# A change to a kernel

A Trainium2 kernel in raw Bass. Each change is traced through the code before it is run; then its result is given, and at the end why.

## The inputs

From the reference program:

~~~python
D_MODEL = 1024
BATCH = 1
SEQ = 1024
DEPTH = 1
D_MIX = D_MODEL
D_A = D_MIX // 2
D_B = D_MIX - D_A
HEAD_DIM = 64
N_GROUPS_A = D_A // HEAD_DIM
N_GROUPS_B = D_B // HEAD_DIM
K_SHORT = 3
K_CONFORMER = 31
K_FFN = 3
D_FF = 2816
D_IN = 3 * D_A + 2 * D_B
RMS_EPS = 1e-6
LN_EPS = 1e-5
DEPTH_2 = 2
N_A = DEPTH_2 // 2
N_B = DEPTH_2 - N_A
EXPAND = 2
A_WIDTH = EXPAND * D_MODEL
POOL_WINDOWS = (2, 4, 8, 16)
N_POOL_GROUPS = len(POOL_WINDOWS)
GROUP_WIDTH = A_WIDTH // N_POOL_GROUPS
N_HEADS = D_MODEL // HEAD_DIM
N_KV_HEADS = max(1, N_HEADS // 8)
GQA_GROUPS = N_HEADS // N_KV_HEADS
B_WIDTH = N_HEADS * HEAD_DIM
WINDOW = 128
BLOCK = 128
N_BUCKETS = 32
MAX_DISTANCE = 128
EPS = 1e-6
NEG_INF = -1e30
_drawn_inputs = setup_inputs
def setup_inputs(seed=0):
    out = dict(first_inputs(seed))
    for name, value in second_inputs(seed + 1).items():
        if name != "x":
            out[name + "_2"] = value
    return out
def setup_inputs(seed=0):
    import zlib
    import numpy as np
    out = dict(_drawn_inputs(seed))
    spreads = {}
    factors = {'conv_b_b': 4.085,
     'ln_b_b': 7.492,
     'norm_g_2': 4.152,
     'ada_b_2': 3.799,
     'a_scale_2': 3.038,
     'kv_norm_g_2': 8.0,
     'kv_ada_b_2': 8.0,
     'b_sinks_2': 64.0,
     'rel_bias_2': 3.25}
    for name, (base, spread) in spreads.items():
        noise = np.random.default_rng([zlib.crc32(name.encode()), seed]).standard_normal(out[name].shape)
        drawn = base * np.exp(spread * noise) if base else spread * noise
        out[name] = __import__('jax').numpy.asarray(drawn.astype(out[name].dtype))
    for name, factor in factors.items():
        out[name] = (out[name] * factor).astype(out[name].dtype)
    return out
~~~

## The kernel

This version passes the check below. Parts that the changes do not touch are left out, as marked.

~~~python
import math
from contextlib import ExitStack
import concourse.bass as bass
from concourse import mybir
P = 128
D = 1024
S = 1024
HALF = S // 2
KT = D // P
DM = 512
MT = DM // P
DFF = 2816
# ... lines 13 to 16 left out
HEADS, HD = 16, 64
BLOCK = 128
NB = S // BLOCK
# ... lines 20 to 36 left out
SLAB_PLACE = [2 * p + h for p in PAIR_PLACES for h in (0, 1)]
# ... lines 38 to 51 left out
def slab_ends():
    ends, t = [], 0
    def products(slabs, crossed=True):
        nonlocal t
        for n in range(slabs):
            ends.append(t + ((3 + n) if crossed else 2 * (n + 1)))
        t += 2 * slabs
# ... lines 59 to 62 left out
    for _ in range(4):
        products(2)
    products(12, False)
    for _ in range(4):
        down()
    products(2)
    for _ in range(FFN_LOOPS - 1):
        products(2), products(2), down()
    products(2), products(2), products(2, False), down(), down()
    for _ in range(GROUPS):
        products(2), products(2, False), products(2, False)
        ends.extend([t + 4, t + 4 + 4 + 16 + 4])
        t += 4
        products(2, False)
# ... lines 77 to 81 left out
    products(2), products(2)
    products(6, False)
    for n in (0, 0, 1, 0, 1, 0):
        down() if n else products(2, False)
# ... lines 86 to 88 left out
def refill_after(g, per=0, times=1):
    need = []
    for i in range(times):
        at = g + (per[0] * i if per else 0)
        older = [o for o in range(at) if SLAB_PLACE[o] == SLAB_PLACE[at]]
        need.append((SLAB_END[older[-1]] if older else 0) - (per[1] * i if per else 0))
# ... lines 95 to 100 left out
def build(nc, x_in, vec_in, slab_in, ada_in, c_in, rel_in, sink_in, row_scratch, skew_scratch, out):
# ... lines 102 to 104 left out
    with root:
        def sb(scope, name, shape, dt=f32):
            return scope.enter_context(nc.sbuf_tensor(name, shape, dt))
        def sem(name):
            return root.enter_context(nc.semaphore(name))
# ... lines 110 to 125 left out
        X = sb(root, "stream", [P, KT, S])
        HH = sb(root, "norm_hi", [P, KT, S], f32r)
        HL = sb(root, "norm_lo", [P, KT, S], f32r)
        WH = [sb(root, f"w_hi{n}", [P, 1024], f32r) for n in range(6)]
        WL = [sb(root, f"w_lo{n}", [P, 1024], f32r) for n in range(6)]
# ... lines 131 to 137 left out
        with ExitStack() as s:
            FYH = sb(s, "ffn_y_hi", [P, 3, S], f32r)
            FYL = sb(s, "ffn_y_lo", [P, 3, S], f32r)
            ADA = sb(s, "ada_raw", [P, 6, 1024])
            c_act = sb(s, "c_act", [P, D])
            SUM_PLAIN = ADA[:, 5, :]
        with ExitStack() as s:
# ... lines 145 to 149 left out
            T = [sb(s, f"temp{n}", [P, 1044]) for n in range(3)]
        with ExitStack() as s:
            Q = sb(s, "q_then_o", [P, KT, S])
            KD = [sb(s, f"keys{n}", [P, S]) for n in range(2)]
            with ExitStack() as s2:
                BIAS = sb(s2, "bias", [P, 8, 2 * BLOCK])
                PB = [sb(s2, f"probs{n}", [P, 4, 2 * BLOCK + 1]) for n in range(4)]
# ... lines 157 to 160 left out
        V = [w[:, :].rearrange("p (b c) -> p b c", b=NB) for w in (WH[0], WL[0])]
        PT = [w[:, :].rearrange("p (k h q) -> p k (h q)", k=2, h=4) for w in (WH[1], WL[1])]
        VT = ZR[0]
        psum = root.enter_context(nc.psum_tensor("psum", [P, 8, 512], f32))
        bank = [psum[:, n, :] for n in range(8)]
        ACC = psum[:, 6:8, :].rearrange("p a b -> p (a b)")
        vec_ready = sem("vec_ready")
        x_ready = [sem(f"x_ready{n}") for n in range(8)]
        rel_ready, sink_ready = sem("rel_ready"), sem("sink_ready")
        setup_done = sem("setup_done")
        distance_blank, distance_done, rows_out, skew_out = (
            sem(n) for n in ("distance_blank", "distance_done", "rows_out", "skew_out"))
        bias_ready = [sem(f"bias_ready{n}") for n in range(4)]
        raw_ready = [sem(f"raw_ready{n}") for n in range(2)]
        keys_ready = sem("keys_ready")
        w_hi_done, slab_ready = sem("w_hi_done"), sem("slab_ready")
        tiles = sem("tiles")
        act_read, dve_read = sem("act_read"), sem("dve_read")
        dve_step = sem("dve_step")
        plain_hi, plain_lo, first_scaled, first_gate = (
            sem(n) for n in ("plain_hi", "plain_lo", "first_scaled", "first_gate"))
        tap_made, tap_added = sem("tap_made"), sem("tap_added")
        square_done, sum_done, stat_done, root_done, rstd_done = (
            sem(n) for n in ("square_done", "sum_done", "stat_done", "root_done", "rstd_done"))
        table_loaded = sem("table_loaded")
        squared_gain, rooted_gain = sem("squared_gain"), sem("rooted_gain")
        spread_done, rstd_copied = sem("spread_done"), sem("rstd_copied")
        ln_pre, ln_spread = sem("ln_pre"), sem("ln_spread")
        norm_done, hi_done, lo_done = sem("norm_done"), sem("hi_done"), sem("lo_done")
        pool_shifted, pool_low = sem("pool_shifted"), sem("pool_low")
        stream_normed, pool_normed, stream_gained = sem("stream_normed"), sem("pool_normed"), sem("stream_gained")
        glu_done, conv_done = sem("glu_done"), sem("conv_done")
        prod_done, my_done, my_hi, my_lo = sem("prod_done"), sem("my_done"), sem("my_hi"), sem("my_lo")
        ln_sum, ln_centred, ln_square, ln_added, ln_var, ln_root, ln_rstd, ln_scaled, ln_silu = (
            sem(n) for n in ("ln_sum", "ln_centred", "ln_square", "ln_added", "ln_var", "ln_root", "ln_rstd",
                             "ln_scaled", "ln_silu"))
        f_conv, f_silu, f_mul, f_hi, f_lo = (sem(n) for n in ("f_conv", "f_silu", "f_mul", "f_hi", "f_lo"))
        c_loaded, c_ready, ada_loaded, ada_summed, ada_read = (
            sem(n) for n in ("c_loaded", "c_ready", "ada_loaded", "ada_summed", "ada_read"))
        gains_done = sem("gains_done")
        p_done, p_hi, p_lo, gy_hi, gy_lo = (sem(n) for n in ("p_done", "p_hi", "p_lo", "gy_hi", "gy_lo"))
        v_turned, v_hi, v_split, ident_zero, ident_done = (
            sem(n) for n in ("v_turned", "v_hi", "v_split", "ident_zero", "ident_done"))
        scored, top_done, exp_done, inv_done, normed, turned, turned_hi, turned_split, mixed, o_read = (
            sem(n) for n in ("scored", "top_done", "exp_done", "inv_done", "normed", "turned",
                             "turned_hi", "turned_split", "mixed", "o_read"))
        sink_negated, sink_set, az_ready = sem("sink_negated"), sem("sink_set"), sem("az_ready")
        az_done, ay_hi, ay_lo, out_done = sem("az_done"), sem("ay_hi"), sem("ay_lo"), sem("out_done")
        def hs(half):
            return slice(HALF * half, HALF * half + HALF)
        def body(t, half=None):
            return t[:, 16:16 + S] if half is None else t[:, 16 + HALF * half:16 + HALF * half + HALF]
        def v(name, n=0):
            return vec[:, VEC[name] + n:VEC[name] + n + 1]
        MIX, FFN, FIN1, POOL, KV, ATT, FIN2 = range(7)
        SUMS_BEFORE = {MIX: 0, FFN: 1, POOL: 2, FIN1: 3, KV: 4, FIN2: 5}
        STATS_BEFORE = {MIX: 0, FFN: 1, POOL: 2, FIN1: 3, KV: 4, FIN2: 5}
# ... lines 218 to 227 left out
        def chunks(u, chunk=0):
            return sum(2 - first_chunk(w) for w in range(u)) + max(0, chunk - first_chunk(u))
# ... lines 230 to 234 left out
            return sum(APPLIED_BEFORE[o] + i <= APPLIED_BEFORE[n] + m for o, i in POOL_LOWS)
        def dve_lows(n, m):
            return APPLIED_BEFORE[n] + m + 1 - pool_lows(n, m)
        def piece(n, m):
            if (n, m) in POOL_LOWS:
                at = HALF * (pool_lows(n, m) % 2)
                if n in (KV, ATT):
# ... lines 242 to 247 stand in the diff
            return 2 * STATS_BEFORE[n] + half + 1
        def gain(n, k):
            if n == MIX:
                return v("mix_g", k)
            if n == FFN:
                return v("ffn_g", k)
            if n == FIN1:
# ... lines 255 to 266 left out
        def _(sp):
# ... lines 268 to 288 left out
            for n in range(2):
                if n:
                    sp.wait_ge(keys_ready, 16)
                keys = slab_in[ATT_SLAB + n, :, :].rearrange("p (k c) -> p k c", k=KT)[:, :, HD * n:HD * n + HD]
                sp.dma_start(RAW[0][:, :].rearrange("p (k c) -> p k c", k=KT)[:, :, HD * n:HD * n + HD], keys
# ... lines 294 to 308 left out
        def _(gp):
            gp.wait_ge(setup_done, 1)
            def split(g, at, place, refill):
# ... lines 312 to 314 left out
                nc.gpsimd.tensor_tensor(WH[place][:, :], RAW[at % 2][:, :], zero[:, :].to_broadcast([P, 1024]),
                                        ALU.add).then_inc(w_hi_done, 1)
                lower(g, at, place)
            def lower(g, at, place):
                gp.wait_ge(w_hi_done, g + 1)
                nc.gpsimd.tensor_tensor(WL[place][:, :], RAW[at % 2][:, :], WH[place][:, :].bitcast(f32),
                                        ALU.subtract).then_inc(slab_ready, 1)
# ... lines 322 to 327 left out
            def piece_low(n, m):
                half, k = divmod(m, 8)
                src = piece(n, m)
                gp.wait_ge(hi_done, APPLIED_BEFORE[n] + m + 1)
                if shift(n, k) is not None:
                    nc.gpsimd.tensor_tensor(src, src, shift(n, k).to_broadcast([P, HALF]), ALU.add).then_inc(pool_shifted, 1)
                    gp.wait_ge(pool_shifted, pool_lows(n, m) - pool_lows(FFN, 15))
                nc.gpsimd.tensor_tensor(HL[:, k, hs(half)], src, HH[:, k, hs(half)].bitcast(f32), ALU.subtract
                                        ).then_inc(pool_low, 1)
            def sums(n, free=None, first=0, last=16):
# ... lines 338 to 340 left out
                for m in range(first, last):
                    half, k = divmod(m, 8)
                    dst = sum_place(n, half)
# ... lines 344 to 348 left out
                    nc.gpsimd.tensor_tensor(dst, squares(n, m - 1) if k == 1 else dst, squares(n, m), ALU.add
# ... lines 350 to 358 left out
            for n in range(1, BLOCK + 1):
                if n == BLOCK or bucket_of(n) != bucket_of(first):
                    b = bucket_of(first)
                    last = nc.gpsimd.tensor_copy(by_distance[:, 2 * BLOCK - n:2 * BLOCK - first],
# ... lines 363 to 383 left out
            for j in range(MT):
# ... lines 385 to 388 left out
                for n in range(2):
                    gp.wait_ge(tap_made, 3 * j + n + 2)
                    nc.gpsimd.tensor_tensor(body(T[0]), body(T[0]), body(T[1]), ALU.add).then_inc(tap_added, 1)
# ... lines 392 to 401 left out
                for half in range(2):
                    gp.wait_ge(my_hi, 2 * j + half + 1)
                    nc.gpsimd.tensor_tensor(MYL[j // 2][:, j % 2, hs(half)], body(T[0], half),
                                            MYH[j // 2][:, j % 2, hs(half)].bitcast(f32), ALU.subtract).then_inc(my_lo, 1)
            for half in range(2):
                dst = body(T[2], half)
                for j in range(1, MT):
# ... lines 409 to 411 left out
                    nc.gpsimd.tensor_tensor(dst, body(UB[3], 0) if j == 1 else dst, body(UB[3], j % 2), ALU.add
# ... lines 413 to 457 left out
            nc.gpsimd.tensor_tensor(sinks[:, :], zero[:, :].to_broadcast([P, HEADS]), sinks[:, :], ALU.subtract
                                    ).then_inc(sink_negated, 1)
            gp.wait_ge(sink_negated, 1)
            def set_sinks(u):
                heads = sinks[:, 8 * (u // 16) + 4 * (u % 2):8 * (u // 16) + 4 * (u % 2) + 4]
                nc.gpsimd.tensor_tensor(PB[u % 4][:, :, 2 * BLOCK:], heads.unsqueeze(2),
                                        zero[:, :].unsqueeze(2).to_broadcast([P, 4, 1]), ALU.add).then_inc(sink_set, 1)
            for u in range(4):
                set_sinks(u)
            for u in range(32):
                lo = BLOCK if (u % 16) // 2 == 0 else 0
# ... lines 469 to 471 left out
                nc.gpsimd.tensor_tensor(PB[u % 4][:, :, lo:2 * BLOCK], PB[u % 4][:, :, lo:2 * BLOCK],
                                        total[:, u % 4, :].unsqueeze(2).to_broadcast([P, 4, 2 * BLOCK - lo]),
# ... lines 474 to 478 left out
            gp.wait_ge(mixed, 32)
            straight(ATT_SLAB + 16, SLABS_USED)
            sums(FIN2, (az_done, 8), last=14)
            for m in range(POOL_FROM, 16):
                gp.wait_ge(stream_gained, m - POOL_FROM + 1)
                gp.wait_ge(rstd_copied, 1)
                part = X[:, m - 8, hs(1)]
                nc.gpsimd.tensor_tensor(part, part, body(T[2], 1), ALU.mult).then_inc(pool_normed, 1)
        @block.tensor
        def _(pe):
            def products(dst, terms):
                for n, (wh, wl, xh, xl) in enumerate(terms):
                    nc.tensor.matmul(dst, wh, xh, start=n == 0, stop=False)
                    nc.tensor.matmul(dst, wh, xl, start=False, stop=False)
                    last = nc.tensor.matmul(dst, wl, xh, start=False, stop=n == len(terms) - 1)
                return last
# ... lines 495 to 497 left out
            def columns(dst, terms):
                for b in range(4):
                    for n, (summed, weight) in enumerate(terms):
                        last = nc.tensor.matmul(dst[:, b:b + 1], summed[:, P * b:P * b + P], weight[:, 0:1],
                                                start=n == 0, stop=n == len(terms) - 1)
                return last
            def across(dst, half):
                for b in range(4):
                    last = nc.tensor.transpose(dst[:, P * b:P * b + P], stat_col[:, half, b:b + 1].to_broadcast([P, P]),
# ... lines 507 to 511 left out
            def slab_tile(t, place, half, at=None):
                terms = []
                for k in range(KT):
                    cols = slice(P * k, P * k + P)
                    terms.append((WH[place][:, cols], WL[place][:, cols], HH[:, k, hs(half)], HL[:, k, hs(half)]))
                products(bank[t % 4] if at is None else at, terms).then_inc(tiles, 1)
# ... lines 518 to 523 left out
            def gated_pair(t, g, norm, before=()):
                pe.wait_ge(slab_ready, g + 2)
                place = SLAB_PLACE[g]
                for half in range(2):
                    for reader, count in before:
                        pe.wait_ge(reader, count - 2 + 2 * half)
                    for k in range(KT):
# ... lines 531 to 539 left out
                        cols = slice(P * k, P * k + P)
                        xh, xl = HH[:, k, hs(half)], HL[:, k, hs(half)]
                        for n in range(2):
                            dst, wh, wl = bank[(t + 2 * half + n) % 4], WH[place + n][:, cols], WL[place + n][:, cols]
                            nc.tensor.matmul(dst, wh, xh, start=k == 0, stop=False)
                            nc.tensor.matmul(dst, wh, xl, start=False, stop=False)
                            last = nc.tensor.matmul(dst, wl, xh, start=False, stop=k == KT - 1)
                            if k == KT - 1:
                                last.then_inc(tiles, 1)
            def pair_job(t, g, place, own_base, before, crossed=True, part=range(4)):
                order = [(0, 0), (1, 0), (0, 1), (1, 1)] if crossed else [(0, 0), (0, 1), (1, 0), (1, 1)]
                for j in part:
# ... lines 552 to 558 left out
            def down_job(t, g, place, own_base, before, yh, yl, norm=None, between=None):
                pe.wait_ge(slab_ready, g + 2)
                for j in range(16):
                    half, e = divmod(j, 8)
# ... lines 563 to 569 left out
                    cols = slice(P * e, P * e + P)
                    products(bank[(t + j) % 4], [(WH[place + r][:, cols], WL[place + r][:, cols],
# ... lines 572 to 577 left out
            for j, (n, half) in enumerate([(0, 0), (1, 0), (0, 1), (1, 1)]):
                pe.wait_ge(slab_ready, n + 1)
                for k in range(KT):
# ... lines 581 to 585 left out
                    cols = slice(P * k, P * k + P)
                    wh, wl, xh, xl = WH[n][:, cols], WL[n][:, cols], HH[:, k, hs(half)], HL[:, k, hs(half)]
# ... lines 588 to 594 left out
            for n in range(6):
                pair_job(16 + 4 * n, 8 + 2 * n, SLAB_PLACE[8 + 2 * n], 16 + 4 * n, [(act_read, 16 + 4 * n)],
                         crossed=False, part=range(3 if n == 5 else 4))
# ... lines 598 to 609 left out
            pair_job(36, 18, SLAB_PLACE[18], 36, [(act_read, 36)], crossed=False, part=(3,))
# ... lines 611 to 619 left out
            def ffn_pairs(i):
                t, g, a, d = FFN_TILE + 4 + 24 * i, FFN_SLAB + 2 + 6 * i, 44 + 8 * i, 64 + 16 * i
                at = FFN_SLAB + 2
                for m in range(2):
                    before = [(act_read, 44), (dve_read, d)] if m == 0 else [(act_read, a + 4)]
                    order = [(0, 0), (1, 0), (0, 1), (1, 1)]
                    for j, (n, half) in enumerate(order):
# ... lines 627 to 630 left out
            with pe.Fori(0, FFN_LOOPS - 1) as i:
# ... lines 632 to 635 left out
                for j in range(16):
                    half, e = divmod(j, 8)
                    freed(j, dve_read, d, [(act_read, a + 8)])
                    cols = slice(P * e, P * e + P)
                    place = SLAB_PLACE[FFN_SLAB + 6]
                    products(bank[(FFN_TILE + 4 + j) % 4], [(WH[place + r][:, cols], WL[place + r][:, cols],
# ... lines 642 to 653 left out
            def pool_turn(i, first_turn=False, last_turn=False):
# ... lines 655 to 678 left out
                def group_product(j, first, before):
                    place = SLAB_PLACE[POOL_SLAB + 6 + first // 2]
                    for m, (e, half) in enumerate([(0, 0), (1, 0), (0, 1), (1, 1)]):
                        pe.wait_ge(before[0], before[1] - 3 + m)
                        terms = []
                        for k in range(4):
                            cols = slice(256 * k + P * e, 256 * k + P * e + P)
                            terms.append((WH[place][:, cols], WL[place][:, cols], PH[:, k, hs(half)], PL[:, k, hs(half)]))
                        products(bank[(j + m) % 4], terms).then_inc(tiles, 1)
# ... lines 688 to 695 left out
                def down(n, j, first):
                    pe.wait_ge(slab_ready, g + n + 2)
                    place = SLAB_PLACE[POOL_SLAB + n]
                    for m in range(16):
                        half, e = divmod(m, 8)
# ... lines 701 to 710 left out
                        cols = slice(P * e, P * e + P)
                        products(bank[(j + m) % 4], [(WH[place + r][:, cols], WL[place + r][:, cols],
# ... lines 713 to 723 left out
            def query_pair(n, part=range(4)):
                g = ATT_SLAB + 2 + 2 * n
                pair_job(Q_TILE + 4 * n, g, SLAB_PLACE[g], 196 + 4 * n, [(act_read, 196 + 4 * n)],
                         crossed=False, part=part)
            gated_pair(Q_TILE, ATT_SLAB + 2, ATT, [(act_read, 196)])
            for n in range(1, 3):
                query_pair(n)
            pe.wait_ge(ident_done, 1)
            for b in range(NB):
                last = nc.tensor.transpose(bank[4 + b // 4][:, P * (b % 4):P * (b % 4) + P],
                                           VT[:, P * b:P * b + P], ident[:, :])
# ... lines 735 to 741 stand in the diff
                slab_tile(Z_TILE + 4 + j, SLAB_PLACE[ATT_SLAB + 12] + j // 2, j % 2, at=bank[4 + j])
            def gate_step(n):
                tile, k = divmod(n, KT)
                e, half = divmod(tile, 2)
                if k == 0:
                    pe.wait_ge(slab_ready, ATT_SLAB + 10 + e + 1)
                    pe.wait_ge(act_read, 212 + tile)
                cols = slice(P * k, P * k + P)
                place = SLAB_PLACE[ATT_SLAB + 10] + e
                wh, wl, xh, xl = WH[place][:, cols], WL[place][:, cols], HH[:, k, hs(half)], HL[:, k, hs(half)]
# ... lines 752 to 756 left out
            def quad(u):
                group, rest = divmod(u, 16)
                blk, quarter = divmod(rest, 2)
                return group, blk, 4 * group + 2 * quarter
            def scores(u):
                group, blk, q_tile = quad(u)
                if u >= 2:
                    pe.wait_ge(top_done, 4 * (u - 1))
                lo = BLOCK if blk == 0 else 0
                keys = slice(BLOCK * blk - BLOCK + lo, BLOCK * blk + BLOCK)
                for pos in range(4):
                    rows = slice(HD * (pos // 2), HD * (pos // 2) + HD)
                    dst = bank[4 + 2 * (u % 2) + pos // 2]
                    last = nc.tensor.matmul(dst[:, 256 * (pos % 2) + lo:256 * (pos % 2) + 256],
                                            Q[rows, q_tile + pos % 2, BLOCK * blk:BLOCK * blk + BLOCK],
                                            KD[group][rows, keys], start=True, stop=True)
                last.then_inc(scored, 1)
            def turn(u):
                pe.wait_ge(normed, u + 1)
                for chunk in range(first_chunk(u), 2):
                    if u:
                        pe.wait_ge(turned_split, chunks(u - 1, chunk + 1))
                    for pos in range(4):
                        last = nc.tensor.transpose(bank[chunk][:, P * pos:P * pos + P],
# ... lines 781 to 795 stand in the diff
                else:
                    second_gate(u - 32)
                if u < 3:
                    query_pair(3, (u + 1,))
                if 4 <= u < 32:
                    for n in ((2 * u - 8, 2 * u - 7) if u < 8 else (u,)):
                        gate_step(n)
                if u >= 4:
# ... lines 804 to 824 left out
            for j in range(32):
# ... lines 826 to 834 left out
                place, cols = SLAB_PLACE[g + 2 * n], slice(P * e, P * e + P)
                yh, yl = ((AYH, AYL), (HH, HL))[n]
                products(bank[(t + j) % 4], [(WH[place + r][:, cols], WL[place + r][:, cols],
# ... lines 838 to 841 left out
            for n, summed in enumerate((sum_place(FIN2, 1), squares(FIN2, 14), squares(FIN2, 15))):
# ... lines 843 to 851 left out
        def _(act):
            loads = [0]
            def weight_hi(g, at, place, refill):
# ... lines 855 to 857 left out
                nc.scalar.copy(WH[place][:, :], RAW[at % 2][:, :]).then_inc(w_hi_done, 1)
# ... lines 859 to 861 left out
            def square(n, m):
                half, k = divmod(m, 8)
# ... lines 864 to 883 left out
            def hi(n, m):
                half, k = divmod(m, 8)
                act.wait_ge(norm_done, APPLIED_BEFORE[n] + m + 1)
                if shift(n, k) is None:
                    nc.scalar.copy(HH[:, k, hs(half)], piece(n, m)).then_inc(hi_done, 1)
# ... lines 889 to 910 left out
            def read_tile(t, dst, func=ACT.Copy, scale=1.0):
                count, b = t if isinstance(t, tuple) else (t, t % 4)
                act.wait_ge(tiles, count + 1)
                nc.scalar.activation(dst, bank[b], func, scale=scale).then_inc(act_read, 1)
# ... lines 915 to 917 left out
            def plain(m):
                half, k = divmod(m, 8)
# ... lines 920 to 972 left out
            for j in range(MT):
# ... lines 974 to 992 left out
                for half in range(2):
                    act.wait_ge(my_done, 2 * j + half + 1)
                    nc.scalar.copy(MYH[j // 2][:, j % 2, hs(half)], body(T[0], half)).then_inc(my_hi, 1)
# ... lines 996 to 1006 left out
            for m, (half, j) in enumerate(LN_ORDER):
# ... lines 1008 to 1015 left out
                nc.scalar.copy(MYH[j // 2][:, j % 2, hs(half)], c).then_inc(my_hi, 1)
# ... lines 1017 to 1025 left out
            def ffn_tile(f, t, b0, free_slot, place, y_free, refill=None):
                for n, (T_n, half) in enumerate(((0, 0), (1, 0), (0, 1), (1, 1))):
# ... lines 1028 to 1036 left out
                nc.scalar.copy(FYH[:, place, :], ACC).then_inc(f_hi, 1)
# ... lines 1038 to 1067 left out
            for half in range(2):
                act.wait_ge(f_mul, FT + half)
                act.wait_ge(tiles, POOL_TILE - 32 + 8 * half + 8)
                nc.scalar.copy(FYH[:, 2, hs(half)], bank[6 + half]).then_inc(f_hi, 1)
# ... lines 1072 to 1081 left out
            def pool_turn(g, first_turn=False):
# ... lines 1083 to 1088 left out
                for n in range(4):
# ... lines 1090 to 1093 left out
                    if first_turn and n == 1:
                        nc.scalar.copy(PH[:, 0, :], body(T[1])).then_inc(p_hi, 1)
# ... lines 1096 to 1105 left out
                    nc.scalar.copy(PH[:, n, :], body(T[1])).then_inc(p_hi, 1)
# ... lines 1107 to 1115 left out
                def y_his(first, base, free):
                    act.wait_ge(tiles, free)
                    for m, (e, half) in enumerate(((0, 0), (1, 0), (0, 1), (1, 1))):
                        act.wait_ge(dve_read, base + m + 1)
                        nc.scalar.copy(GYH[:, e, hs(half)], body(T[1 + e], half)).then_inc(gy_hi, 1)
# ... lines 1121 to 1133 left out
            def key_copy(half, m):
# ... lines 1135 to 1137 left out
                n, side = divmod(m, 2)
                ins = nc.scalar.copy(KD[n][HD * side:HD * side + HD, hs(half)],
                                     bank[(t + 2 * half) % 4][HD * n:HD * n + HD, :])
                if m == 3:
                    ins.then_inc(act_read, 1)
# ... lines 1143 to 1150 left out
            def load_bias(n):
                act.dma_start(BIAS[:, 4 * (n % 2):4 * (n % 2) + 4, :],
                              bass.AP(skew_scratch.tensor, skew_scratch.offset + 4 * n * RLEN * P + BLOCK - 1,
                                      [[RLEN - 1, P], [RLEN * P, 4], [1, 2 * BLOCK]])).then_inc(bias_ready[n], 16)
# ... lines 1155 to 1164 left out
            load_bias(1)
            t = Q_TILE
            for n in range(4):
                for j, (e, half) in enumerate([(0, 0), (1, 0), (0, 1), (1, 1)] if n == 0 else
                                              [(0, 0), (0, 1), (1, 0), (1, 1)]):
                    if n < 3:
                        read_tile(t + 4 * n + j, Q[:, 2 * n + e, hs(half)], scale=HD ** -0.5)
                    if n == 0 and j % 2:
# ... lines 1173 to 1179 stand in the diff
                if u in (7, 15, 23, 31):
                    n = (7, 15, 23, 31).index(u)
                    read_tile((Z_TILE + n, 3), ZR[n // 2][:, hs(n % 2)])
                if 3 <= u < 35:
                    w = u - 3
                    for chunk in range(first_chunk(w), 2):
                        act.wait_ge(turned, chunks(w, chunk + 1))
                        if w:
                            act.wait_ge(mixed, w)
                        nc.scalar.copy(PT[0][:, chunk, :], bank[chunk]).then_inc(turned_hi, 1)
                if u < 32:
                    lo = BLOCK if (u % 16) // 2 == 0 else 0
                    act.wait_ge(sink_set, u + 1)
                    for pos in range(4):
                        act.wait_ge(top_done, 4 * u + pos + 1)
                        ins = nc.scalar.activation(PB[u % 4][:, pos, lo:], PB[u % 4][:, pos, lo:], ACT.Exp,
                                                   bias=neg_top[:, u % 4, pos:pos + 1], scale=-1.0,
                                                   accum_out=total[:, u % 4, pos:pos + 1])
                    ins.then_inc(exp_done, 1)
                if u == 32:
# ... lines 1200 to 1202 left out
                if u == 33:
                    for e in range(2):
                        act.wait_ge(az_done, e + 1)
                        nc.scalar.copy(AYH[:, e, :], Q[:, e, :]).then_inc(ay_hi, 1)
# ... lines 1207 to 1211 left out
            for n in range(1, 4):
# ... lines 1213 to 1218 left out
                for e in range(2):
                    act.wait_ge(az_done, 2 * n + e + 1)
                    nc.scalar.copy((HH if n == 3 else AYH)[:, e, :], Q[:, 2 * n + e, :]).then_inc(ay_hi, 1)
# ... lines 1222 to 1230 left out
            def last_gain(m):
                part = X[:, m - 8, hs(1)]
                nc.scalar.activation(part, part, ACT.Identity, bias=zero[:, :], scale=gain(FIN2, m - 8)
# ... lines 1234 to 1238 left out
            nc.scalar.copy(body(T[2], 1), bank[7]).then_inc(rstd_copied, 1)
        @block.vector
        def _(dve):
            steps = [0]
            def step(ins):
                steps[0] += 1
                ins.then_inc(dve_step, 1)
# ... lines 1246 to 1249 left out
            def scaled(n, m):
                half, k = divmod(m, 8)
# ... lines 1252 to 1260 left out
            def low(n, m):
                if (n, m) in POOL_LOWS:
                    return
                half, k = divmod(m, 8)
                dve.wait_ge(hi_done, APPLIED_BEFORE[n] + m + 1)
                src = piece(n, m)
                if shift(n, k) is None:
                    ins = nc.vector.tensor_tensor(HL[:, k, hs(half)], src, HH[:, k, hs(half)].bitcast(f32), ALU.subtract)
                else:
                    ins = nc.vector.scalar_tensor_tensor(HL[:, k, hs(half)], src, shift(n, k),
                                                         HH[:, k, hs(half)].bitcast(f32), ALU.add, ALU.subtract)
                ins.then_inc(lo_done, 1)
# ... lines 1273 to 1295 left out
            def norm_stream(n, m):
                half, k = divmod(m, 8)
                if k == 0:
                    dve.wait_ge(spread_done, spreads(n, half))
                part = X[:, k, hs(half)]
                r = stat_bank(n, half)
                nc.vector.scalar_tensor_tensor(part, part, gain(n, k), r, ALU.mult, ALU.mult).then_inc(stream_normed, 1)
            def add_down(t, b0, d, gate=None, behind=None):
                dve.wait_ge(dve_read, d)
                for j in range(16):
                    half, e = divmod(j, 8)
                    dve.wait_ge(tiles, t + j + 1)
                    part = X[:, e, hs(half)]
                    src = bank[(b0 + j) % 4]
                    if gate is None:
                        ins = nc.vector.tensor_tensor(part, src, part, ALU.add)
                    else:
                        ins = nc.vector.scalar_tensor_tensor(part, src, mods[:, gate + e:gate + e + 1], part,
                                                             ALU.mult, ALU.add)
                    ins.then_inc(dve_read, 1)
# ... lines 1316 to 1332 left out
            def plain_low(m):
                half, k = divmod(m, 8)
                dve.wait_ge(plain_hi, m + 1)
                nc.vector.scalar_tensor_tensor(HL[:, k, hs(half)], X[:, k, hs(half)], v("mix_g", k),
                                               HH[:, k, hs(half)].bitcast(f32), ALU.mult, ALU.subtract
                                               ).then_inc(plain_lo, 1)
            def slab_low(g):
                dve.wait_ge(w_hi_done, g + 1)
                nc.vector.tensor_tensor(WL[g][:, :], RAW[g][:, :], WH[g][:, :].bitcast(f32), ALU.subtract
                                        ).then_inc(slab_ready, 1)
            slab_low(0)
            def first_sum(m):
                half, k = divmod(m, 8)
# ... lines 1346 to 1350 left out
                dst = body(T[2], half)
                nc.vector.tensor_tensor(dst, squares(MIX, m - 1) if k == 1 else dst, squares(MIX, m), ALU.add
# ... lines 1353 to 1371 left out
            def conv_taps(first, last):
                for n in range(first, last):
                    j, tap = divmod(n, TAPS)
# ... lines 1375 to 1377 left out
                    if tap == 0:
# ... lines 1379 to 1381 left out
                        step(nc.vector.tensor_scalar(ACC, window, w, v("conv_b_b", j), ALU.mult, ALU.add))
                    elif tap < TAPS - 1:
                        step(nc.vector.scalar_tensor_tensor(ACC, window, w, ACC, ALU.mult, ALU.add))
                    else:
                        nc.vector.scalar_tensor_tensor(body(UB[(j + 4) % 5]), window, w, ACC, ALU.mult, ALU.add
                                                       ).then_inc(conv_done, 1)
            def ln_sums(n):
                dve.wait_ge(conv_done, n + 1)
                for half in range(2):
# ... lines 1391 to 1393 left out
                    nc.vector.tensor_tensor(body(UB[3], half) if n == MT - 1 else acc, body(UB[4], half) if n == 1 else acc,
                                            body(UB[(n + 4) % 5], half), ALU.add).then_inc(ln_pre, 1)
# ... lines 1396 to 1401 left out
            def add_out(n, behind=None):
                if n:
                    dve.wait_ge(dve_read, 16 * n)
                for m in range(16):
                    half, e = divmod(m, 8)
                    dve.wait_ge(tiles, OUT_TILE + 16 * n + m + 1)
                    part = X[:, e, hs(half)]
                    nc.vector.tensor_tensor(part, bank[(OUT_TILE + m) % 4], part, ALU.add).then_inc(dve_read, 1)
                    if behind:
                        behind(m)
            def centre(m):
                half, j = divmod(m, MT)
                dve.wait_ge(ln_sum, half + 1)
                c = body(UB[(j + 4) % 5], half)
                nc.vector.scalar_tensor_tensor(c, bank[4 + half], -1.0 / DM, c, ALU.mult, ALU.add).then_inc(ln_centred, 1)
# ... lines 1417 to 1425 left out
            def ln_low(m):
                half, j = LN_ORDER[m]
                dve.wait_ge(my_hi, 8 + m + 1)
                nc.vector.tensor_tensor(MYL[j // 2][:, j % 2, hs(half)], body(UB[(j + 4) % 5], half),
                                        MYH[j // 2][:, j % 2, hs(half)].bitcast(f32), ALU.subtract).then_inc(my_lo, 1)
# ... lines 1431 to 1452 left out
            nc.vector.tensor_scalar(gain_sq[:, :], gain_sq[:, :], 1e-6, None, ALU.add).then_inc(squared_gain, 1)
# ... lines 1454 to 1459 left out
            def ffn_conv(f, a, first_step, taps, free=True, last=False):
# ... lines 1461 to 1463 left out
                ins = nc.vector.tensor_scalar(ACC, T[0][:, 15:15 + S], taps(0), None, ALU.mult)
                ins.then_inc(dve_step, 1)
                dve.wait_ge(dve_step, first_step + 1)
                ins = nc.vector.scalar_tensor_tensor(ACC, T[0][:, 16:16 + S], taps(1), ACC, ALU.mult, ALU.add)
                ins.then_inc(dve_step, 1)
                dve.wait_ge(dve_step, first_step + 2)
                nc.vector.scalar_tensor_tensor(ACC, T[0][:, 17:17 + S], taps(2), ACC, ALU.mult, ALU.add
# ... lines 1471 to 1476 left out
            def ffn_lo(f, place):
                dve.wait_ge(f_hi, f + 1)
                nc.vector.tensor_tensor(FYL[:, place, :], ACC, FYH[:, place, :].bitcast(f32), ALU.subtract
# ... lines 1480 to 1482 left out
            def ada_products(turn, at, count):
                dve.wait_ge(ada_loaded, 16 * turn + 16)
                dve.wait_ge(ada_read, turn + 1)
                for n in range(count):
                    ins = nc.vector.tensor_tensor_reduce(out=ADA[:, n, :], in0=ADA[:, n, :], in1=c_act[:, :], scale=1.0,
                                                         scalar=0.0, op0=ALU.mult, op1=ALU.add,
                                                         accum_out=ada_sum[:, n:n + 1])
                ins.then_inc(ada_summed, 1)
                dve.wait_ge(ada_summed, turn + 1)
                nc.vector.tensor_tensor(mods[:, bass.ds(at, count)], ada_sum[:, 0:count],
                                        vec[:, bass.ds(VEC["ada_b"] + at, count)], ALU.add).then_inc(ada_read, 1)
# ... lines 1494 to 1514 left out
            for at, scale, base_col in ((0, SCALE0, VEC["norm2_g"]), (KT, SCALEKV, VEC["kv_g"]),
                                        (2 * KT, SCALE1, VEC["norm2_g"] + KT)):
                nc.vector.scalar_tensor_tensor(gains[:, at:at + KT], mods[:, scale:scale + KT], 1.0,
                                               vec[:, base_col:base_col + KT], ALU.add, ALU.mult).then_inc(gains_done, 1)
# ... lines 1519 to 1528 left out
            def last_low(half):
                dve.wait_ge(f_hi, FT + half)
                nc.vector.tensor_tensor(FYL[:, 2, hs(half)], bank[6 + half], FYH[:, 2, hs(half)].bitcast(f32),
                                        ALU.subtract).then_inc(f_lo, 1)
# ... lines 1533 to 1540 left out
            for g in range(GROUPS):
                w = POOL_WINDOWS[g]
                t, a, d = POOL_TILE + 56 * g, 128 + 16 * g, 240 + 40 * g
                for n in range(4):
# ... lines 1545 to 1550 left out
                    src, width = 0, 1
                    for m in range(g + 1):
                        dst = order[m]
                        step(nc.vector.tensor_tensor(body(T[dst]), body(T[src]), T[src][:, 16 - width:16 - width + S],
                                                     ALU.add))
                        src, width = dst, 2 * width
                    edge = w - 1
                    step(nc.vector.scalar_tensor_tensor(T[1][:, 16:16 + S], T[src][:, 16:16 + S], 1.0 / w,
                                                        T[0][:, 16:16 + S], ALU.mult, ALU.subtract))
                    step(nc.vector.tensor_tensor(T[1][:, 16:16 + edge], T[src][:, 16:16 + edge], inv_count[:, 0:edge],
                                                 ALU.mult))
                    nc.vector.tensor_tensor(T[1][:, 16:16 + edge], T[1][:, 16:16 + edge], T[0][:, 16:16 + edge],
                                            ALU.subtract).then_inc(p_done, 1)
                    dve.wait_ge(p_hi, 4 * g + n + 1)
                    nc.vector.tensor_tensor(PL[:, n, :], body(T[1]), PH[:, n, :].bitcast(f32), ALU.subtract
# ... lines 1566 to 1569 left out
                def group_y(first, t0, gates_read, d0):
                    for half in range(2):
# ... lines 1572 to 1577 left out
                        for e in range(2):
                            m = 2 * half + e
                            dve.wait_ge(gy_hi, 8 * g + 2 * first + m + 1)
                            nc.vector.tensor_tensor(GYL[:, e, hs(half)], body(T[1 + e], half),
                                                    GYH[:, e, hs(half)].bitcast(f32), ALU.subtract).then_inc(gy_lo, 1)
# ... lines 1583 to 1585 left out
                        norm_stream(FIN1, m)
                    dve.wait_ge(stream_normed, 16)
                add_down(t + 20, 0, d + 4, GATE0)
                group_y(2, t + 36, a + 16, d + 20)
                if g == GROUPS - 1:
                    dve.wait_ge(gy_lo, 8 * GROUPS)
                add_down(t + 40, 0, d + 24, GATE0,
                         behind=(lambda j: apply_early(KV, j)) if g == GROUPS - 1 else None)
# ... lines 1594 to 1603 stand in the diff
                r, lo = u % 4, BLOCK if blk == 0 else 0
                if rest < 2:
                    dve.wait_ge(bias_ready[2 * group + quarter], 16)
                dve.wait_ge(scored, u + 1)
                if u >= 4:
                    dve.wait_ge(turned, chunks(u - 3))
                if u == 0:
                    dve.wait_ge(sink_negated, 1)
                for pos in range(4):
                    head = 8 * group + 4 * quarter + pos
                    scores = bank[4 + 2 * (u % 2) + pos // 2][:, 256 * (pos % 2) + lo:256 * (pos % 2) + 256]
                    nc.vector.tensor_tensor_reduce(out=PB[r][:, pos, lo:2 * BLOCK], in0=scores,
                                                   in1=BIAS[:, 4 * quarter + pos, lo:], scale=-1.0,
                                                   scalar=sinks[:, head:head + 1], op0=ALU.add, op1=ALU.min,
                                                   accum_out=neg_top[:, r, pos:pos + 1]).then_inc(top_done, 1)
            def keep_mixed(w):
                group, rest = divmod(w, 16)
                blk, quarter = divmod(rest, 2)
# ... lines 1622 to 1630 stand in the diff
                    if n == 0:
                        dve.wait_ge(az_ready, e + 1)
                        dve.wait_ge(o_read, 16)
                    else:
                        dve.wait_ge(act_read, 212 + 4 * n + 2 * e + 2)
                    z = ZR[e][:, :] if n == 0 else AZ[:, e, :]
                    nc.vector.tensor_tensor(Q[:, 2 * n + e, :], Q[:, 2 * n + e, :], z, ALU.mult).then_inc(az_done, 1)
            def gated_lo(n):
                for e in range(2):
                    dve.wait_ge(ay_hi, 2 * n + e + 1)
                    yh, yl = (HH, HL) if n == 3 else (AYH, AYL)
                    nc.vector.tensor_tensor(yl[:, e, :], Q[:, 2 * n + e, :], yh[:, e, :].bitcast(f32), ALU.subtract
                                            ).then_inc(ay_lo, 1)
            for u in range(32 + 4):
                if u < 32:
                    soften(u)
                if u == 35:
                    gated_lo(0)
                if u >= 4:
                    keep_mixed(u - 4)
                if 1 <= u < 33:
                    r = (u - 1) % 4
                    dve.wait_ge(exp_done, u)
                    nc.vector.reciprocal(total[:, r, :], total[:, r, :]).then_inc(inv_done, 1)
                if u == 33:
                    gated(0)
                if 3 <= u < 35:
                    w = u - 3
                    for chunk in range(first_chunk(w), 2):
                        dve.wait_ge(turned_hi, chunks(w, chunk + 1))
                        nc.vector.tensor_tensor(PT[1][:, chunk, :], bank[chunk], PT[0][:, chunk, :].bitcast(f32),
                                                ALU.subtract).then_inc(turned_split, 1)
            dve.wait_ge(o_read, 32)
            for n in range(1, 3):
                first = Z_TILE + 8 + 20 * (n - 1)
# ... lines 1666 to 1671 left out
            for j in range(32):
# ... lines 1673 to 1676 left out
                part = X[:, e, hs(half)]
                nc.vector.scalar_tensor_tensor(part, bank[(first + j) % 4], mods[:, GATE1 + e:GATE1 + e + 1], part,
                                               ALU.mult, ALU.add).then_inc(dve_read, 1)
# ... lines 1680 to 1686 left out
def kernel(x, norm_mix_g, w_in, conv_a_w, conv_b_w, conv_b_b, ln_b_g, ln_b_b, w_out, norm_ffn_g, w_gate, w_up,
# ... lines 1688 to 1724 left out
    for g in range(2):
        k = w_kv[:, HD * g:HD * g + HD]
        slabs.append(column_slab(np.concatenate([k, k], axis=1), 0))
    slabs.append(column_slab(w_kv, 1))
# ... lines 1729 to 1762 left out
~~~

## The check

Each version is built for the chip and then run in the instruction-level simulator with its race detector on. The run must end, and the outputs must be finite and agree with the reference within bounds. A version can fail by a data race, a semaphore race, a deadlock, NaN or inf, wrong values, a read of memory that it has not written, or a refusal by the build. The simulator fills memory that was never written with NaN and refuses most reads of bytes that still belong to an earlier tile.

## Change 1, to the kernel above

~~~diff
--- before.py
+++ after.py
@@ -242,6 +242,8 @@
                     return PB[3][:, :, :].rearrange("p a b -> p (a b)")[:, 4 + at:4 + at + HALF]
                 return (UB[3] if n == MIX else T[1])[:, 16 + at:16 + at + HALF]
             return bank[6 + m % 2]
+        def values(n, group):
+            return bank[4 + n].rearrange("p (b c) -> p b c", b=4)[:, :, HD * group:HD * group + HD]
         def stat_bank(n, half):
             return bank[(6 if n == FIN1 else 4) + half]
         def spreads(n, half):
@@ -735,7 +737,7 @@
                 if b % 4 == 3:
                     last.then_inc(v_turned, 1)
             query_pair(3, (0,))
-            pe.wait_ge(v_split, 2)
+            pe.wait_ge(v_split, 4)
             def second_gate(j):
                 pe.wait_ge(slab_ready, ATT_SLAB + 12 + j // 2 + 1)
                 pe.wait_ge(top_done, 4 * (31 + j // 2))
@@ -781,15 +783,16 @@
                                                    PB[u % 4][:, pos, BLOCK * chunk:BLOCK * chunk + BLOCK], ident[:, :])
                     last.then_inc(turned, 1)
             def mix_values(u):
-                _, blk, _ = quad(u)
+                group, blk, _ = quad(u)
                 pe.wait_ge(turned_split, chunks(u + 1))
                 if u >= 1:
                     pe.wait_ge(o_read, u)
                 terms = []
                 for chunk in range(1 if blk == 0 else 0, 2):
-                    b = blk - 1 + chunk
-                    terms.append((V[0][:, b, :], V[1][:, b, :], PT[0][:, chunk, :], PT[1][:, chunk, :]))
-                products(bank[2], terms).then_inc(mixed, 1)
+                    terms += [(blk - 1 + chunk, PT[0][:, chunk, :]), (blk - 1 + chunk, PT[1][:, chunk, :])]
+                for i, (b, probs) in enumerate(terms):
+                    last = nc.tensor.matmul(bank[2], V[group][:, b, :], probs, start=i == 0, stop=i == len(terms) - 1)
+                last.then_inc(mixed, 1)
             for u in range(32 + 4):
                 if u < 32:
                     scores(u)
@@ -1173,7 +1176,8 @@
                         weight_his(ATT_SLAB + 6 + j // 2, ATT_SLAB + 7 + j // 2)
             for n in range(2):
                 act.wait_ge(v_turned, n + 1)
-                nc.scalar.copy(WH[0][:, 512 * n:512 * n + 512], bank[4 + n]).then_inc(v_hi, 1)
+                for group in range(2):
+                    nc.scalar.copy(V[group][:, 4 * n:4 * n + 4, 0:HD], values(n, group)).then_inc(v_hi, 1)
             for u in range(32 + 4):
                 if u < 4:
                     read_tile(Q_TILE + 12 + u, Q[:, 6 + u // 2, hs(u % 2)], scale=HD ** -0.5)
@@ -1594,10 +1598,11 @@
             apply(KV, 16 - STAT_AT[KV])
             apply(ATT)
             for n in range(2):
-                dve.wait_ge(v_hi, n + 1)
-                cols = slice(512 * n, 512 * n + 512)
-                nc.vector.tensor_tensor(WL[0][:, cols], bank[4 + n], WH[0][:, cols].bitcast(f32), ALU.subtract
-                                        ).then_inc(v_split, 1)
+                for group in range(2):
+                    dve.wait_ge(v_hi, 2 * n + group + 1)
+                    nc.vector.tensor_tensor(V[group][:, 4 * n:4 * n + 4, HD:2 * HD], values(n, group),
+                                            V[group][:, 4 * n:4 * n + 4, 0:HD].bitcast(f32), ALU.subtract
+                                            ).then_inc(v_split, 1)
             def soften(u):
                 group, rest = divmod(u, 16)
                 blk, quarter = divmod(rest, 2)
@@ -1622,9 +1627,11 @@
                 tile = 4 * group + 2 * quarter
                 dve.wait_ge(mixed, w + 1)
                 for side in range(2):
-                    src = bank[2][HD * group:HD * group + HD, 2 * BLOCK * side:2 * BLOCK * side + 2 * BLOCK]
-                    ins = nc.vector.tensor_copy(Q[HD * side:HD * side + HD, tile:tile + 2, BLOCK * blk:BLOCK * blk + BLOCK],
-                                                src.rearrange("p (a b) -> p a b", a=2))
+                    cols = slice(2 * BLOCK * side, 2 * BLOCK * side + 2 * BLOCK)
+                    of_hi, of_lo = (bank[2][HD * part:HD * part + HD, cols].rearrange("p (a b) -> p a b", a=2)
+                                    for part in range(2))
+                    ins = nc.vector.tensor_tensor(
+                        Q[HD * side:HD * side + HD, tile:tile + 2, BLOCK * blk:BLOCK * blk + BLOCK], of_hi, of_lo, ALU.add)
                 ins.then_inc(o_read, 1)
             def gated(n):
                 for e in range(2):
~~~

### Trace

1. The hunks in order.
- `values(n, group)`: new view of `bank[4 + n]`, four blocks, 64 columns of each block.
- PE wait before the second gates: `v_split` 2 becomes 4.
- `mix_values`: stationary operand is now `V[group][:, b, :]`, with two matmuls per chunk instead of three, into `bank[2]`.
- ACT: four copies (n, group) into `V[group][:, 4n:4n+4, 0:64]`, each adding 1 to `v_hi`.
- DVE: four subtracts into `V[group][..., 64:128]`, each waiting `v_hi >= 2n+group+1` and adding 1 to `v_split`.
- `keep_mixed`: two copies out of `bank[2]` become two `tensor_tensor` adds. Each has both inputs in `bank[2]`, at partitions 0 and 64.

2. Is the view right? `bank[4+n]` is [128, 512], which splits as b=4, c=128. The slice `HD*group : HD*group+HD` gives 0:64 or 64:128, so the shape is [128, 4, 64]. The transposes write block b at `P * (b % 4)` of `bank[4 + b // 4]`, so value columns of head group 0 are 0:64 and those of group 1 are 64:128. Destination `V[group][:, 4n:4n+4, 0:HD]` has the same shape. `V` has 8 blocks of 128 columns over `WH[0]` and `WL[0]`. Shapes agree.

3. Are all bytes of `V` written before the first read? ACT fills 0:64 of all eight blocks in both tensors, and DVE fills 64:128 likewise. Four `v_split` increments then exist, and `pe.wait_ge(v_split, 4)` stands before the attention loop, hence before the first `mix_values`. The final count depends on all four `v_hi` values. Coverage is complete.

4. `WL[0]` gains an ACT writer. Could an older PE read of it still be running? ACT first waits `v_turned >= n+1`, raised by a transpose. The Trainium skill, on the tensor engine, says matmuls start and complete in program order, so older matmuls that used place 0 are finished. Matmuls queued behind, such as `query_pair(3, (0,))`, use `SLAB_PLACE` of their own slab. The table is left out, but place 0 was already overwritten at this point in both halves. No new hazard is visible.

5. Semaphore counts. The ACT order is (0,0), (0,1), (1,0), (1,1), giving `v_hi` 1, 2, 3, 4. DVE waits for 1, 2, 3, 4 in the same order. There is one incrementer per semaphore, and no cycle: ACT waits on PE's transposes, which stand before PE's `v_split` wait, DVE waits only on ACT, and PE on DVE.

6. Which banks do the two engines read at the same moment? Trip n=0, group=0: ACT reads columns 0:64 of each block of `bank[4]` and adds 1. DVE is released by `dve.wait_ge(v_hi, 1)` and reads `bank[4]` for its subtract. ACT's next instruction is the (0,1) copy. Its only wait, `act.wait_ge(v_turned, 1)`, was met before the inner loop, so it reads `bank[4]` at 64:128 of each block. Is anything ordering that copy against DVE's subtract? ACT waits on no `v_split`, and DVE's wait asks only for `v_hi >= 1`, which the earlier copy supplied. Nothing orders them.

7. Does disjointness of the columns help? Both accesses cover partitions 0 to 127 of one bank. The Trainium skill's PSUM page states that two different engines on one bank and quadrant collide even when both only read and touch disjoint columns, with an error raised and mostly wrong data for readers. The pair is therefore a PSUM bank conflict.

8. Was that pair present before? The old ACT trip n=0 read all of `bank[4]` once. DVE's read of `bank[4]` followed it through `v_hi >= 1`, while ACT had moved on to `bank[5]`. The new inner loop removes that separation. The same happens for n=1 on `bank[5]`: DVE's (1,0) subtract starts at `v_hi` 3, beside ACT's (1,1) copy. Trip (0,1) of DVE waits for 2, by which time ACT is on `bank[5]`; that one is clean.

9. Is an overlap likely in time? DVE's preceding `apply(ATT)` fed the query products, and the value transposes come after query products on PE, so DVE tends to be waiting. Each ACT copy covers 256 elements, and ACT issues the next at once. An overlap is expected rather than rare.

10. `mix_values` arithmetic. For u=0 (blk 0), only chunk 1: b=0, two matmuls, start then stop. For u=2 (blk 1), four matmuls over b=0 and b=1. The output is [128, 512]: rows 0:64 hold V_hi times the probabilities, rows 64:128 hold V_lo times them. Start is set once per group, so accumulation is sound. For u=16, group is 1 and `V[1]` is used. The reuse wait `o_read >= u` and the split wait `chunks(u + 1)` remain.

11. `keep_mixed` operands. `of_hi` and `of_lo` are [64, 2, 256]-sized views at partitions 0 and 64, if a=2 splits 256 columns: `2 * BLOCK * side` spans 256, giving [64, 2, 128], matching Q's two tiles by 128. Correction: the shape is [64, 2, 128], and it matches. Both inputs, however, lie in PSUM. The Trainium skill's PSUM page allows a VectorE instruction at most one tensor input there; given two, the second reads as zeros with no error. That would drop the V_lo part. Whether the build refuses this is not shown, and the size of the lost part against the bound is unknown.

12. Ranking. Two faults stand. The two-PSUM-input add breaks a hardware rule and would show first only if the build checks it; the stated behaviour is silent zeros. The unordered ACT and DVE reads of `bank[4]` come earlier in execution than any `keep_mixed`, and no line closes them. The forecast is a PSUM bank conflict reported between ACT's (0,1) copy and DVE's (0,0) subtract, with a build refusal of the add as the main alternative.

Verdict before the run: it fails with a data race (chance of passing: 18 in 100).

### Result

The version was refused by the build.

~~~text
AssertionError: tensor_tensor: in0 and in1 cannot both be in PSUM; an instruction reads at most one non-scalar input from PSUM (copy one to SBUF first)
  line 1767, in kernel: build(nc, *aps, row_scratch, skew_scratch, out)
  line 1244, in build: @block.vector
  line 1657, in _: keep_mixed(u - 4)
  line 1633, in keep_mixed: ins = nc.vector.tensor_tensor(
~~~

## Trying a fix

Step 11 found it: line 1633 in `keep_mixed`, reached from line 1657, passes `of_hi` and `of_lo`, both from `bank[2]`, as in0 and in1. One part must reach SBUF first, with a wait between. The collision of steps 6 to 8 is closed too.

~~~diff
--- before.py
+++ after.py
@@ -206,4 +206,5 @@
                              "turned_hi", "turned_split", "mixed", "o_read"))
         sink_negated, sink_set, az_ready = sem("sink_negated"), sem("sink_set"), sem("az_ready")
+        mixed_copied = sem("mixed_copied")
         az_done, ay_hi, ay_lo, out_done = sem("az_done"), sem("ay_hi"), sem("ay_lo"), sem("out_done")
         def hs(half):
@@ -1600,5 +1601,5 @@
             for n in range(2):
                 for group in range(2):
-                    dve.wait_ge(v_hi, 2 * n + group + 1)
+                    dve.wait_ge(v_hi, 2 * n + 2)
                     nc.vector.tensor_tensor(V[group][:, 4 * n:4 * n + 4, HD:2 * HD], values(n, group),
                                             V[group][:, 4 * n:4 * n + 4, 0:HD].bitcast(f32), ALU.subtract
@@ -1627,10 +1628,14 @@
                 tile = 4 * group + 2 * quarter
                 dve.wait_ge(mixed, w + 1)
+                def mixed_part(side, part):
+                    cols = slice(2 * BLOCK * side, 2 * BLOCK * side + 2 * BLOCK)
+                    return bank[2][HD * part:HD * part + HD, cols].rearrange("p (a b) -> p a b", a=2)
+                def kept(side):
+                    return Q[HD * side:HD * side + HD, tile:tile + 2, BLOCK * blk:BLOCK * blk + BLOCK]
                 for side in range(2):
-                    cols = slice(2 * BLOCK * side, 2 * BLOCK * side + 2 * BLOCK)
-                    of_hi, of_lo = (bank[2][HD * part:HD * part + HD, cols].rearrange("p (a b) -> p a b", a=2)
-                                    for part in range(2))
-                    ins = nc.vector.tensor_tensor(
-                        Q[HD * side:HD * side + HD, tile:tile + 2, BLOCK * blk:BLOCK * blk + BLOCK], of_hi, of_lo, ALU.add)
+                    nc.vector.tensor_copy(kept(side), mixed_part(side, 1 - side)).then_inc(mixed_copied, 1)
+                dve.wait_ge(mixed_copied, 2 * w + 2)
+                for side in range(2):
+                    ins = nc.vector.tensor_tensor(kept(side), mixed_part(side, side), kept(side), ALU.add)
                 ins.then_inc(o_read, 1)
             def gated(n):
~~~

Each add now reads one part from `bank[2]` and the other from `Q`, both at partition 64 * side. `mixed_copied` reaches 2w + 2 before the adds, and `o_read` still follows the last add. `v_hi` 2 and 4 put both ACT copies out of each bank before DVE reads it. The four increments of `v_split` remain. The new risks are one more semaphore and a left-out wait that still expects the old `v_hi` or `v_split` counts. Chance of passing: 85 in 100.

The patched version passed the check.

The run confirms that the builder takes the add with one input in `bank[2]` and one in `Q`, and it showed no fault from a left-out wait under the new counts; the patched version was not run on a chip. The patch cures the fault and keeps the two parts side by side in `V[group]` and the two matmuls per chunk. It adds two copies to each call of `keep_mixed`. It gives up DVE's (n, 0) subtract beside ACT's (n, 1) copy. No run tested that hunk alone, so the need for it rests on the code and the skill page and not on a run.

## Why change 1 failed

The rule that decides the case is stated by the message and, for VectorE, by the Trainium skill on PSUM: one instruction takes at most one tensor input from PSUM. The first call, `keep_mixed(u - 4)` at `u` = 4 with `side` 0, already breaks it, and no semaphore value or order of events matters. Before the change, `tensor_copy` had a single PSUM input, because each value product was summed whole in the 64 rows of its head group.

On a chip. The build refuses this version, so no program exists and nothing reaches a chip.

The trace in hindsight. Step 12 ranked the faults wrongly. It set the build refusal below the bank conflict because "the stated behaviour is silent zeros", and because the reads of `bank[4]` "come earlier in execution". A build check comes before any execution, so execution order could not rank these two. The skill's sentence about zeros describes the chip, so it gave no reason to rank a refusal by the builder lower. The printed check names "a refusal by the build" as a way to fail, and both operands were plainly `bank[2]` at one call.

The second fault, in steps 6 to 8, holds by the code, but no run reached it. The patched version does not have it: `dve.wait_ge(v_hi, 2 * n + 2)` holds DVE until both ACT copies from `bank[4 + n]` are done. The overlap that step 9 expects was never measured.

To carry over. When a change gives a VectorE instruction a second tensor input, or moves one of its two inputs, check the memory of both; a `[P, 1]` scalar operand does not count. If both are in PSUM, the rule is broken (the skill's PSUM page exempts the inputs of its `MATCH_VALUE_LOAD` pairs), and for `tensor_tensor` the build refuses it ahead of any fault that needs the kernel to run.
